# A change to a kernel

A Trainium2 kernel in raw Bass. Each change is traced through the code before it is run; then its result is given, and at the end why.

## The inputs

From the reference program:

~~~python
D_MODEL = 2048
BATCH = 1
SEQ = 256
DEPTH = 1
POOL_WINDOWS = (2, 4, 8, 16)
POOL_GROUPS = 4
POOL_WIDTH = D_MODEL // 2
POOL_GROUP_DIM = POOL_WIDTH // POOL_GROUPS
GLA_HEADS = 4
GLA_KEY_DIM = D_MODEL // 2
GLA_VALUE_DIM = D_MODEL
GLA_HEAD_K = GLA_KEY_DIM // GLA_HEADS
GLA_HEAD_V = GLA_VALUE_DIM // GLA_HEADS
GLA_GATE_RANK = 16
GLA_GATE_TAU = 16.0
GLA_CHUNK = 64
D_FF = -(-8 * D_MODEL // (3 * 256)) * 256
N_BRANCHES = 2
EPS = 1e-6
IN_SIZES = (POOL_WIDTH, GLA_KEY_DIM, GLA_KEY_DIM, GLA_VALUE_DIM, GLA_GATE_RANK, GLA_VALUE_DIM, N_BRANCHES * D_MODEL)
D_IN = sum(IN_SIZES)
DEPTH_2 = 2
MEM_TOKENS = 256
ROPE_THETA = 10000.0
Q_BLOCK = 128
MLA_HEADS = D_MODEL // 256
QK_NOPE_DIM = 128
QK_ROPE_DIM = 64
QK_HEAD_DIM = QK_NOPE_DIM + QK_ROPE_DIM
V_HEAD_DIM = 128
Q_LORA_RANK = D_MODEL // 4
KV_LORA_RANK = D_MODEL // 8
MLA_WIDTH = MLA_HEADS * V_HEAD_DIM
CONV_WIDTH = D_MODEL // 4
CONV_K = 3
MEM_HEADS = 4
MEM_HEAD_DIM = D_MODEL // 16
def setup_inputs(seed=0):
    out = dict(first_inputs(seed))
    for name, value in second_inputs(seed + 1).items():
        if name != "x":
            out[name + "_2"] = value
    return out
def setup_inputs(seed=0):
    import zlib
    import numpy as np
    out = dict(_drawn_inputs(seed))
    spreads = {}
    factors = {'b_branch_gates': 8.0,
     'q_norm_g_2': 8.0,
     'kv_norm_g_2': 8.0,
     'mem_norm_g_2': 8.0,
     'post_norm_g_2': 3.627}
    for name, (base, spread) in spreads.items():
        noise = np.random.default_rng([zlib.crc32(name.encode()), seed]).standard_normal(out[name].shape)
        drawn = base * np.exp(spread * noise) if base else spread * noise
        out[name] = __import__('jax').numpy.asarray(drawn.astype(out[name].dtype))
    for name, factor in factors.items():
        out[name] = (out[name] * factor).astype(out[name].dtype)
    return out
~~~

## The kernel

This version passes the check below. Parts that the changes do not touch are left out, as marked.

~~~python
from contextlib import ExitStack
import numpy as np
import concourse.bass as bass
from concourse import mybir
F32 = mybir.dt.float32
F32R = mybir.dt.float32r
I32 = mybir.dt.int32
ACT = mybir.ActivationFunctionType
ALU = mybir.AluOpType
AX = mybir.AxisListType
T = 256
DM = 2048
EPS = 1e-6
NRAW, NSPLIT, AHEAD = 6, 4, 3
LAST, NLAST = "o13", 8
# ... lines 16 to 19 left out
QK0 = 72
TWO_PI = 6.283185307179586
# ... lines 22 to 37 left out
def shape_constants():
# ... lines 39 to 54 left out
    for g, w in enumerate((2, 4, 8, 16)):
        for t in range(256):
            lo = max(t + 1 - w, 0)
# ... lines 58 to 63 left out
    def __init__(self, name, act, cols, kts, per=2, gain=None, swap=False, ev=("d", 2)):
        self.name, self.act, self.cols, self.kts, self.per = name, act, cols, list(kts), per
# ... lines 66 to 144 left out
        self.first, self.end, self.evac, self.slabs, self.slab_at = {}, {}, {}, [], []
# ... lines 146 to 189 left out
BETWEEN = ("mv1", "mk1")
ADDS, TURNS = (4, 6, 8, 11), 9
MEM_FROM, MEM_LOADS, MEM_SPLITS = ("d30", "o00"), ((-16, -15, 6, 10), (4, 5, 14, 20)), ((1, 5, 12, 16), (8, 12, 20, 26))
ROUNDS = ((56, 60, 63, 69), (70, 74, 77, 81), (96, 100, 103, 107), (118, 122, 125, 129), (140, 144, 147, 151),
# ... lines 194 to 201 stand in the diff
class Waits:
    def __init__(self, engine):
        self.engine, self.seen = engine, {}
    def wait_ge(self, sem, value):
        if self.seen.get(id(sem), 0) < value:
            self.seen[id(sem)] = value
            self.engine.wait_ge(sem, value)
class Memory:
    pass
def buffers(nc, ctx):
    m = Memory()
    base = 1152
    def at(name, shape, off, dt=F32):
        return nc.alloc_sbuf_tensor_at(name, shape, dt, offset=base + int(off * 1024))
# ... lines 216 to 219 left out
    m.pb = {i: ctx.enter_context(nc.psum_tensor(f"pb{i}", [128, 512], F32)) for i in (4, 5, 6, 7)}
# ... lines 221 to 235 left out
    m.xsq = at("xsq", [128, 16, T], RC)
    m.xsum = at("xsum", [128, T], 204.5)
    m.warm = at("warm", [128, 512], 180, F32R)
    m.hT = halves("hT", 16, RA, RA + 16)
    m.p_tm = at("p_tm", [128, 2, 1024], RB)
    m.dT = halves("dT", 8, RB + 16, RB + 24)
# ... lines 242 to 253 left out
    m.HQ = [at(f"hq{h}", [128, 2, 2, 128], RC + 8 * h + 4) for h in range(4)]
    m.HK = [at(f"hk{h}", [128, 2, 2, 128], RC + 8 * h + 6) for h in range(4)]
    m.oT = [halves(f"oT{h}", 4, RC + 8 * h, RC + 8 * h + 4) for h in range(4)]
    m.ring = ([at(f"stg{i}", [128, 2, 512], 180 + 4 * i) for i in range(2)]
              + [at(f"g2{i}", [128, 2, 512], 200.5 + 4 * i) for i in range(2)])
# ... lines 259 to 267 left out
    m.msq = at("msq", [128, 16, T], RC + 40)
# ... lines 269 to 276 left out
    m.memS = [[at(f"memS{n}{i}", [128, 4, T], o) for i, o in enumerate((first, 4.5))] for n, first in ((0, 196), (1, 208))]
    m.facc = at("facc", [128, 2, DM], RC + 16)
    m.FST = [at(f"fst{i}", [128, 2, 512], RC + 32 + 4 * i) for i in range(2)]
    m.fT = [halves("fT0", 12, RA, RA + 12), halves("fT1", 12, RC + 40, RC + 52)]
# ... lines 281 to 286 stand in the diff
    m.qT = [halves(f"qT{i}", 2, RC + 16 + 4 * i, RC + 18 + 4 * i) for i in range(2)]
    m.qTr = [halves(f"qTr{i}", 1, RC + 24 + 2 * i, RC + 25 + 2 * i) for i in range(2)]
    m.kT = [halves(f"kT{i}", 2, RC + 28 + 4 * i, RC + 30 + 4 * i) for i in range(2)]
    m.qmT = halves("qmT", 4, RC + 28, RC + 32)
# ... lines 291 to 323 left out
    def gcol(name, i):
        o = GAINS[name][0] + i
        return m.gain[:, o:o + 1]
    m.gcol = gcol
# ... lines 328 to 344 left out
    return next(i for i, (_, end) in enumerate(PIECES) if k < end)
# ... lines 346 to 361 left out
def sync_program(nc, s, m, a, cst, cpool, gains, out, p):
# ... lines 363 to 375 left out
    def load_x(i):
        k = slice(*PIECES[i])
        e.dma_start(m.xT[:, k, :], a["xT"][:, k, :]).then_inc(s[f"d_t{i}"], 16)
    def spread(dst, src):
        e.dma_start(dst[:, :], src.broadcast_to([128, DM])).then_inc(s["d_bc"], 16)
    def memory_again(n):
        for c in range(4):
            yield p.first[MEM_FROM[n]] + MEM_LOADS[n][c]
            if n:
                w.wait_ge(s["mm"], p.end["mv1"])
                w.wait_ge(s["yt_t"], 12)
            if c >= 2:
                w.wait_ge(s["mem_l"], 16 * n + 4 + 4 * (c - 1))
# ... lines 389 to 394 stand in the diff
        yield 13
        e.dma_start(m.wpool[:, :, :], a["w_pool"][0].rearrange("g (c p) d -> p (g c) d", p=128)).then_inc(s["d_wp"], 16)
        yield 30
        e.dma_start(m.wgu[:, :], a["w_gate_up"]).then_inc(s["d_wgu"], 16)
        for c in range(2):
            e.dma_start(m.BI[c][:, :], a["b_gate"][0:1, part(c)].broadcast_to([128, 512])).then_inc(s["d_bg"], 16)
        yield 50
        e.dma_start(m.cM[:, :], cst[:, C_M:C_M + 512]).then_inc(s["d_cm"], 16)
        e.dma_start(m.cMask[:, :], cst[:, C_MASK:C_MASK + 896]).then_inc(s["d_cm"], 16)
# ... lines 404 to 413 stand in the diff
        yield p.end["ya3"] + 1
        w.wait_ge(s["mm"], p.end["ya3"])
        spread(m.BC, a["norm_mix_post"])
        yield p.end["yb3"] + 1
        w.wait_ge(s["av_m"], 8)
# ... lines 419 to 422 left out
        for c in range(4):
            yield 483 + 3 * c
            w.wait_ge(s["mm"], p.end["yb3"])
            w.wait_ge(s["mix_t"], 2)
# ... lines 427 to 458 left out
    for half in range(2):
# ... lines 460 to 471 left out
        e.tensor_tensor(m.rs[name], m.var[name], m.neg_half, ALU.pow).then_inc(s["rstd"], 1)
    def last_part(dst, bc, loads):
        w.wait_ge(s["d_bc"], loads)
        for half in range(2):
            e.tensor_tensor(dst[:, half, part(3)], dst[:, half, part(3)], bc[:, part(3)], ALU.mult).then_inc(s["scl"], 1)
    inverse_root("x")
    for h in range(4):
        for half in range(2):
# ... lines 480 to 498 left out
    for half in range(2):
# ... lines 500 to 502 left out
def tensor_program(nc, s, m, p):
# ... lines 504 to 506 left out
    bank = {}
    def free(b):
        if b in bank:
            w.wait_ge(s[bank[b][0]], bank[b][1])
    def turn(b, j, src):
        w.wait_ge(s["d_id"], 16)
        for half in range(2):
            o = j * T + half * 128
            ins = e.transpose(pb[b][:, o:o + 128], src[half], ident[:, :])
        return ins
    def turn_pair(b, src, f0):
        for j in range(2):
            ins = turn(b, j, [src[:, half, (f0 + j) * 128:(f0 + j + 1) * 128] for half in range(2)])
        return ins
    def row_sums(at0, src, sem, value, done, stat):
# ... lines 522 to 525 left out
        for half in range(2):
            ins = e.matmul(pb[5][:, half:half + 1], src[:, half * 128:half * 128 + 128], m.ones, start=True, stop=True)
        ins.then_inc(s[done], 1)
        bank[5] = ("st_v", RS[stat])
    def pool(c):
        for i in range(2):
# ... lines 532 to 536 left out
            for f in range(2):
# ... lines 538 to 540 left out
                ins = e.matmul(pb[4 + i][:, o + 128:o + T], late, win[:, 1, 128:T], start=False, stop=True,
                               skip_group_check=True)
            ins.then_inc(s["pool_m"], 1)
        for i in range(2):
# ... lines 545 to 548 left out
            for f in range(2):
                o, cols = pb[4 + i][:, f * T:(f + 1) * T], slice(f * 128, (f + 1) * 128)
                for h in range(2):
                    (wh, wl), (dh, dl) = ([y[:, ft0 + h, :] for y in x] for x in (m.wpS, m.dT))
                    e.matmul(o, wh[:, cols], dh, start=(h == 0), stop=False)
                    e.matmul(o, wl[:, cols], dh, start=False, stop=False)
                    ins = e.matmul(o, wh[:, cols], dl, start=False, stop=(h == 1))
            ins.then_inc(s["pool_m"], 1)
            bank[4 + i] = ("paT_l", 2 * j + 2)
    def decay():
        for i in range(4):
            half, c = i // 2, i % 2
            b = 4 + i % 2
            yield DECAY[i]
            free(b)
            w.wait_ge(s["ev_d"], p.evac["g"])
            w.wait_ge(s["gu"], 2)
# ... lines 566 to 582 stand in the diff
        yield at0 + 2
        free(4)
        w.wait_ge(s["la_d"], 16)
        w.wait_ge(s["d_cm"], 32)
        for half in range(2):
            for ft in range(2):
                c0, o = h * 256 + ft * 128, half * 256 + ft * 128
                ins = e.matmul(pb[4][:, o:o + 128], m.la[:, half, c0:c0 + 128], m.cM[:, half * 128:half * 128 + 128],
                               start=True, stop=True)
        ins.then_inc(s["sc_m"], 1)
        bank[4] = ("g_c", 2 * h + 1)
        for i in range(2):
            yield at0 + 22 + i
            free(4 + i)
            w.wait_ge(s["e_m"], 16 * h + 16)
            for j in range(4):
                for ft in range(2):
                    ins = e.matmul(pb[4 + i][:, j * 128:j * 128 + 128], E[:, 4 * i + j, 0, ft, :], E[:, 4 * i + j, 1, ft, :],
                                   start=(ft == 0), stop=(ft == 1))
            ins.then_inc(s["lev_m"], 1)
            bank[4 + i] = ("at_d", 9 * h + 1 + 2 * i)
        yield at0 + 31
        w.wait_ge(s["at_d"], 9 * h + 9)
        w.wait_ge(s["ev_d"], p.evac[f"v{h}"])
        for half, of in ((0, ((0, 0),)), (1, ((2, 0), (1, 1)))):
            for i, (block, rows) in enumerate(of):
                for n, (x, y) in enumerate(((0, 0), (0, 1), (1, 0))):
                    ins = e.matmul(pb[4 + half][:, :], m.ATS[x][:, block, :], V[y][:, rows, :], start=(i == 0 and n == 0),
# ... lines 611 to 622 stand in the diff
            yield p.end[f"yb{c}"] + 5 + i
            free(6 + i)
            w.wait_ge(s["mix_d"], c + 1)
            turn_pair(6 + i, m.ring[2 * (c % 2)], 2 * i).then_inc(s["mix_t"], 1)
            bank[6 + i] = ("mix_l", 2 * c + i + 1)
    def mk_turns(l):
        for i in range(2):
            yield p.end[f"mk{l}"] + (2, 9)[l] + 2 * i
            free(6 + i)
            w.wait_ge(s["ev_a"], p.evac[f"mk{l}"])
            turn_pair(6 + i, m.MST[l], 2 * i).then_inc(s["mk_t"], 1)
            bank[6 + i] = ("mk_c", 2 * l + i + 1)
# ... lines 635 to 642 left out
    def lat_turns(l, name, n, at0):
        S = m.S2[S2_OF[name]]
# ... lines 645 to 652 left out
    def attention(l, r, which):
        idx = 2 * (6 * l + r)
        if which == 0:
# ... lines 656 to 658 left out
            if r < 2:
# ... lines 660 to 662 left out
                for ln in range(2):
                    h = 2 * r + ln
                    for qh in range(2):
# ... lines 666 to 668 left out
                        ins = e.matmul(o, m.qmT[1][:, h, qs], m.mkS[0][:, h, :], start=False, stop=True)
                    ins.then_inc(s["sc"], 1)
            else:
# ... lines 672 to 676 left out
                for ln in range(2):
                    for qh in range(2):
# ... lines 679 to 683 left out
                        ins = e.matmul(o, m.qTr[j][ln][:, 0, qs], m.kpeT[1][:, 0, :], start=False, stop=True)
                    ins.then_inc(s["sc"], 1)
        if which == 1:
            for ln in range(2):
                free(6 + ln)
                w.wait_ge(s["ex"], 2 * (idx + ln) + 2)
                for kk in range(2):
                    ins = turn(6 + ln, kk, [m.P[ln][:, qh, kk * 128:kk * 128 + 128] for qh in range(2)])
                ins.then_inc(s["pt_t"], 1)
                bank[6 + ln] = ("pt_c", idx + ln + 1)
        if which == 2:
            for ln in range(2):
                h = 2 * r + ln if r < 2 else 2 * (r - 2) + ln
                w.wait_ge(s["pt_c"], idx + ln + 1)
                for qh in range(2):
                    for kk in range(2):
                        v = m.mv[l][:, kk, h * 128:h * 128 + 128] if r < 2 else m.vt[:, kk, h, :]
                        ins = e.matmul(pb[4 + ln][:, qh * 128:qh * 128 + 128], m.PT[ln][:, kk, qh * 128:qh * 128 + 128], v,
# ... lines 702 to 710 left out
    def uq_turn(l, j):
        S = m.S2[S2_OF[f"uq{j}"]]
        free(6)
        w.wait_ge(s["ev_a"], p.evac[f"uq{l}{j}"])
        for f in range(2):
            ins = turn(6, f, [S[:, half, f * 192:f * 192 + 128] for half in range(2)])
        ins.then_inc(s["uq_t"], 1)
        bank[6] = ("uq_l", 4 * l + j + 1)
# ... lines 719 to 722 left out
        bank[7] = ("uqr_l", 2 * (4 * l + j + 1))
    def layer(l):
# ... lines 725 to 731 left out
        bank[7] = ("kp_l", l + 1)
# ... lines 733 to 762 left out
        for i in range(2):
            yield L + 171 + 2 * i
            free(6 + i)
            w.wait_ge(s["ev_d"], p.evac[f"xi{l}"])
            turn_pair(6 + i, m.S2[0], 2 * i).then_inc(s["u_t"], 1)
            bank[6 + i] = ("u_c", 2 * l + i + 1)
        for i in range(2):
            yield L + 186 + i
            free(6 + i)
            w.wait_ge(s["ev_d"], p.evac[f"gb{l}_"])
            turn_pair(6 + i, m.gates[2], 2 * i).then_inc(s["gb_t"], 1)
            bank[6 + i] = ("gbm", 2 * l + i + 1)
    def background():
        yield from row_sums(20, m.xsum, "xrd", 5, "xss", "x")
        yield from pool(0)
# ... lines 778 to 784 stand in the diff
        yield from mk_turns(0)
        yield from residual_turns(0, [p.end["wo3"] + 21 + i for i in range(8)])
        for l in range(2):
            yield from residual_turns(l + 1, [p.first[BETWEEN[l]] + TURNS + 2 * i for i in range(8)])
# ... lines 789 to 791 left out
    w.wait_ge(s["warm"], 1)
    for _ in range(9):
        e.matmul(pb[4][:, :], m.warm[:, 0:128], m.warm[:, :], start=True, stop=True)
# ... lines 795 to 797 left out
    for i, g in enumerate(p.groups):
# ... lines 799 to 802 left out
        for k in g.kts:
# ... lines 804 to 817 left out
            else:
                sem, value = ready(p, g.act, k, layer_of)
# ... lines 820 to 825 left out
            at0 = (n - p.slabs[j][2]) * g.n
            c = slice(at0, at0 + g.n)
            first, last = k == g.kts[0], k == g.kts[-1]
            if g.swap:
# ... lines 830 to 833 left out
                ins = e.matmul(o, hs, al[:, kk, :], start=False, stop=last)
            elif n == 0:
                for x, y, sem in ((ah, h, "hi"), (al, h, "hT_l"), (ah, l, "lo")):
                    w.wait_ge(s[sem], 1)
                    for half in range(2):
                        ins = e.matmul(acc[:, half, :], x[:, 0, half * 128:half * 128 + 128], y[:, c], start=(sem == "hi"),
                                       stop=False)
            elif g.name.startswith("ukv"):
# ... lines 842 to 847 left out
                for half in range(2):
# ... lines 849 to 851 left out
                    ins = e.matmul(o, al[:, kk, t], h[:, c], start=False, stop=last, skip_group_check=True)
            else:
                for half in range(1 if g.name == LAST else 2):
# ... lines 855 to 858 left out
                    ins = e.matmul(o, al[:, kk, t], h[:, c], start=False, stop=last)
# ... lines 860 to 875 left out
def scalar_program(nc, s, m, xT, lead, p):
    e = nc.scalar
    w = Waits(e)
    sq = [0]
    e.dma_start(m.lead[:, 0:16 + T], lead).then_inc(s["d_t0"], 16)
    for i in (1, 2):
        k = slice(*PIECES[i])
        e.dma_start(m.xT[:, k, :], xT[:, k, :]).then_inc(s[f"d_t{i}"], 16)
    w.wait_ge(s["nh"], 2)
    e.activation(m.first, m.ones, ACT.Copy).then_inc(s["sq0"], 1)
    def squares(src, into):
        n = 1
        for d in src.shape[1:]:
            n *= d
        if sq[0]:
            w.wait_ge(s["sq"], sq[0])
        sq[0] += 1
# ... lines 893 to 898 stand in the diff
            e.activation(dst[:, k0 + j, :], view(b)[:, j, :], ACT.Copy, scale=m.gcol(gname, g0 + j)).then_inc(s[sem], 1)
    def taken(i, name, dst, func=ACT.Copy, scale=None, n=512):
        acc = m.pm[p.groups.index(p.g[name]) % 2]
        w.wait_ge(s["mm"], p.end[name])
        for half in range(2):
            e.activation(dst[:, half, 0:n], acc[:, half, 0:n], func, scale=m.rs[scale][:, half:half + 1]
                         ).then_inc(s["ev_a"], 1)
    def out_squares(name, key, c):
        acc = m.pm[p.groups.index(p.g[name]) % 2]
        w.wait_ge(s["mm"], p.end[name])
        for half in range(2):
            squares(acc[:, half, :], m.ssq[key][:, half * 4 + c:half * 4 + c + 1])
    def out_last(name, dst):
        acc = m.pm[p.groups.index(p.g[name]) % 2]
        for half in range(2):
            e.activation(dst[:, half, part(3)], acc[:, half, :], ACT.Copy).then_inc(s["ev_a"], 1)
    def attention(l, r, which):
        idx = 2 * (6 * l + r)
        if which == 0:
            for ln in range(2):
                nb, ls = m.lane[ln][1], m.lane[ln][2]
                scale = 128.0 ** -0.5 if r < 2 else 192.0 ** -0.5
# ... lines 921 to 923 left out
                for qh in range(2):
                    e.activation(m.P[ln][:, qh, :], m.pb[4 + ln][:, qh * T:qh * T + T], ACT.Exp, bias=nb[:, qh:qh + 1],
                                 scale=scale, accum_out=ls[:, qh:qh + 1]).then_inc(s["ex"], 1)
# ... lines 927 to 935 left out
        before = {"uq0": ("kv_t", l + 1), "uq1": ("qm_t", 2 * l + 2), "uq2": ("uq_t", 4 * l + 2),
                  "uq3": ("uq_t", 4 * l + 3)}[key]
# ... lines 938 to 973 left out
    def memory_high(n, c):
# ... lines 975 to 981 left out
        for k in range(4):
            e.activation((m.memA, m.memB)[n][c // 2][0][:, c % 2 * 4 + k, :], m.memS[n][c % 2][:, k, :], ACT.Copy,
                         scale=m.gcol("mem1", 4 * c + k)).then_inc(s["mem_h"], 1)
# ... lines 985 to 990 left out
        for half in range(2):
# ... lines 992 to 1016 left out
        for half in range(2):
# ... lines 1018 to 1025 left out
        for half in range(2):
# ... lines 1027 to 1030 left out
        for half in range(2):
# ... lines 1032 to 1128 left out
    def background():
# ... lines 1130 to 1152 left out
        w.wait_ge(s["rstd"], RS["x"])
        taken(0, "p0", m.p_tm[:, :, part(0)], scale="x")
        yield from pooled(0)
        yield p.end["p1"]
        taken(0, "p1", m.p_tm[:, :, part(1)], scale="x")
        yield p.end["g"] - 6
        w.wait_ge(s["d_wgu"], 16)
        e.activation(m.wguS[:, :], m.wgu[:, :], ACT.Copy).then_inc(s["gu"], 1)
        yield p.end["g"]
        w.wait_ge(s["mm"], p.end["g"])
        e.activation(m.glrT[:, :], m.pm[0][0:96, 0, 0:T], ACT.Copy).then_inc(s["g_h"], 1)
        yield from pooled(1)
        for i in range(4):
            yield DECAY[i] + 3
            w.wait_ge(s["la_d"], 3 * i + 3)
            e.activation(m.latmp[:, i, :], m.latmp[:, i, :], ACT.Exp, scale=-1.0).then_inc(s["la_a"], 1)
# ... lines 1169 to 1175 stand in the diff
                yield DECAY[3] + 4
# ... lines 1177 to 1189 stand in the diff
            for half in range(2):
                e.activation(m.HV[h][0][:, half, :], acc[:, half, :], ACT.Copy, scale=m.rs["x"][:, half:half + 1]
                             ).then_inc(s["v_h"], 1)
            yield p.end[f"v{h}"] + 3
            w.wait_ge(s["sc_m"], h + 1)
            if h:
                w.wait_ge(s["sd"], 17 * h)
            G = m.pb[4][:, :].rearrange("p (h f t) -> p h f t", h=2, f=2)
            e.activation(m.G[:, 0:2, :, :], G, ACT.Copy).then_inc(s["g_c"], 1)
            w.wait_ge(s["g_c"], 2 * h + 1)
# ... lines 1200 to 1211 stand in the diff
            if h:
                w.wait_ge(s["av_m"], 2 * h)
            e.activation(m.ATS[0][:, :, :], m.AT[:, :, :], ACT.Copy).then_inc(s["a_h"], 1)
            yield p.end[f"v{h}"] + 32
# ... lines 1216 to 1227 stand in the diff
                e.activation(G[:, :, :], G[:, :, :], ACT.Sigmoid).then_inc(s["sig"], 1)
            for i in range(2):
                yield p.end[f"yb{c}"] + (6 if c == 3 else 11) + i
                w.wait_ge(s["av_m"], 8)
                if c == 3:
                    w.wait_ge(s["mix_t"], i + 1)
                else:
                    w.wait_ge(s["mx_r"], c + 1)
                e.activation(m.mixT[0][:, 4 * c + 2 * i:4 * c + 2 * i + 2, :],
                             view(6 + i) if c == 3 else m.turned[:, 2 * i:2 * i + 2, :], ACT.Copy).then_inc(s["mix_h"], 1)
                if c == 3:
                    w.wait_ge(s["rp"], 17 + 4 * i)
                    e.activation((m.sinT, m.cosT)[i][:, :, :], (m.rtmp[0][:, 1, :, :], m.rtmp[3][:, 0, :, :])[i], ACT.Sin
                                 ).then_inc(s["rp_a"], 1)
# ... lines 1242 to 1326 left out
def vector_program(nc, s, m, p):
# ... lines 1328 to 1330 left out
    def view(b, n=2):
        return m.pb[b][:, 0:n * T].rearrange("p (n t) -> p n t", t=T)
    def turn(src, at0, sem, written, value):
        yield at0
        w.wait_ge(s[written], value)
        for row in range(4):
            of = src[32 * row:32 * row + 32, :, :].rearrange("p h (k r c) -> p h k r c", r=4, c=32)
            for r in range(4):
                if r % 2 == 0:
                    yield at0 + 2 * row + r // 2
# ... lines 1341 to 1346 stand in the diff
                        ALU.subtract).then_inc(s[sem], 1)
    def low(b, dst, k0, n, after, value, sem):
        w.wait_ge(s[after], value)
        e.tensor_tensor(dst[1][:, k0:k0 + n, :], view(b, n), dst[0][:, k0:k0 + n, :].bitcast(F32), ALU.subtract
                        ).then_inc(s[sem], 1)
    def low_gain(b, dst, k0, gname, g0, after, value, sem):
        w.wait_ge(s["d_gain"], 16)
        w.wait_ge(s[after], value)
        for j in range(2):
            e.scalar_tensor_tensor(dst[1][:, k0 + j, :], view(b)[:, j, :], m.gcol(gname, g0 + j),
                                   dst[0][:, k0 + j, :].bitcast(F32), ALU.mult, ALU.subtract).then_inc(s[sem], 1)
    def variance(name, width, squares, four=True):
        src = m.ssq[name]
        w.wait_ge(s["sq"], squares)
        if four:
            e.tensor_reduce(m.sum[name], src.rearrange("p (h c) -> p h c", h=2), AX.X, ALU.add).then_inc(s["st_r"], 1)
            red[0] += 1
            w.wait_ge(s["st_r"], red[0])
            src = m.sum[name]
        e.tensor_scalar(m.var[name], src, 1.0 / width, EPS, ALU.mult, ALU.add).then_inc(s["st_v"], 1)
# ... lines 1367 to 1384 left out
        e.tensor_scalar(m.var[name], m.pb[5][:, 0:2], 1.0 / DM, EPS, ALU.mult, ALU.add).then_inc(s["st_v"], 1)
# ... lines 1386 to 1391 left out
        for half in range(2):
            e.tensor_tensor(dst[:, half, part(c)], acc[:, half, :], bc[:, part(c)], ALU.mult).then_inc(s["ev_d"], 1)
    def add(r, tag, src, cs):
        for half in range(2):
            e.scalar_tensor_tensor(m.X[:, half, cs], src[:, half, cs], m.rs[tag][:, half:half + 1], m.X[:, half, cs],
                                   ALU.mult, ALU.add).then_inc(s["xr"], 1)
    def last_halves():
        acc, src = banks(LAST), m.ssq["lay1"].rearrange("p (h c) -> p h c", h=2)
# ... lines 1400 to 1405 left out
        for half in range(2):
# ... lines 1407 to 1410 left out
            e.tensor_tensor(m.WO2[:, half, part(3)], acc[:, half, :], m.BC3[:, part(3)], ALU.mult).then_inc(s["ev_d"], 1)
# ... lines 1412 to 1458 left out
        e.tensor_tensor(v[0], x1, cb, ALU.mult).then_inc(s["rp"], 1)
        e.tensor_tensor(v[1], x2, sb, ALU.mult).then_inc(s["rp"], 1)
        e.tensor_tensor(v[2], x2, cb, ALU.mult).then_inc(s["rp"], 1)
        e.tensor_tensor(v[3], x1, sb, ALU.mult).then_inc(s["rp"], 1)
        w.wait_ge(s["rp"], first + 2)
        e.tensor_tensor(d1, v[0], v[1], ALU.subtract).then_inc(s["rp"], 1)
        w.wait_ge(s["rp"], first + 4)
        e.tensor_tensor(d2, v[2], v[3], ALU.add).then_inc(s["rp"], 1)
    def rope_tables():
# ... lines 1468 to 1484 left out
        rest, src = TWO_PI, an
        for i, bits in enumerate((8, 18, 29, 48)):
            c = float(np.floor(rest * 2.0 ** bits + 0.5) / 2.0 ** bits) if bits < 48 else float(np.float32(rest))
            rest -= c
            for part_of in (qh, ql):
                step(e.scalar_tensor_tensor, r, part_of, -c, src, ALU.mult, ALU.add)
                src = r
# ... lines 1492 to 1499 left out
    def attention(l, r, which):
        idx = 2 * (6 * l + r)
        scale = 128.0 ** -0.5 if r < 2 else 192.0 ** -0.5
# ... lines 1503 to 1540 left out
    def uq_rope(l, j):
        S = m.S2[S2_OF[f"uq{j}"]][:, :, 0:384].rearrange("p a (h d) -> p a h d", h=2)
# ... lines 1543 to 1563 left out
        e.tensor_copy(m.kpd[:, :, 64:128], m.kpd[:, :, 0:64]).then_inc(s["rp"], 1)
# ... lines 1565 to 1638 left out
        for half in range(2):
# ... lines 1640 to 1660 left out
    def diagonal(h):
        yield DECAY[3] + 11 if h == 0 else p.end[f"qk{h}"] + 8
        w.wait_ge(s["ev_a"], p.evac[f"qk{h}"])
        if h:
            w.wait_ge(s["at_d"], 9 * h)
        R, D = m.ring[h % 2], m.TMP[:, 0:4, :].rearrange("p (h a) t -> p h (a t)", h=2)
# ... lines 1667 to 1672 stand in the diff
        yield at0
        acc = banks(f"v{h}")
        if h >= 2:
            w.wait_ge(s["av_m"], 2 * h - 2)
        w.wait_ge(s["la_m"], 4)
        for half in range(2):
            w.wait_ge(s["v_h"], 2 * h + half + 1)
            e.scalar_tensor_tensor(m.HV[h][1][:, half, :], acc[:, half, :], m.rs["x"][:, half:half + 1],
                                   m.HV[h][0][:, half, :].bitcast(F32), ALU.mult, ALU.subtract).then_inc(s["ev_d"], 1)
        for n, (l, mm) in enumerate(WORKED):
            yield at0 + 4 + n
            w.wait_ge(s["g_c"], 2 * h + 2)
            if h:
                w.wait_ge(s["lev_m"], 2 * h)
            if l == 7:
                end, middle = (G[:, b, :, c:c + 1].broadcast_to([128, 2, 64]) for b, c in ((0, 0), (1, 63)))
                e.tensor_tensor(E[:, 7, 0, :, 0:64], end, G[:, 0, :, 0:64], ALU.subtract).then_inc(s["sd"], 1)
                w.wait_ge(s["sd"], 17 * h + DIFFS[0])
                e.tensor_tensor(E[:, 7, 0, :, 64:128], E[:, 0, 0, :, 64:128], end, ALU.add).then_inc(s["sd"], 1)
                e.tensor_copy(E[:, 7, 1, :, 0:64], G[:, 1, :, 0:64]).then_inc(s["sd"], 1)
                e.tensor_tensor(E[:, 7, 1, :, 64:128], G[:, 1, :, 64:128], middle, ALU.add).then_inc(s["sd"], 1)
                continue
            if l != 6:
                to = strided(G, 256 + mm - 1, (257, 2), (2 * mm, 128 // mm), (0, mm))
                e.tensor_tensor(key_columns(E, l, mm), to, woven(G, 256, mm), ALU.subtract).then_inc(s["sd"], 1)
            if l == 0:
                e.tensor_copy(query_columns(E, l, mm), woven(G, 0, mm)).then_inc(s["sd"], 1)
# ... lines 1700 to 1709 stand in the diff
                ke, qe = E[:, 7, 0, :, :], E[:, 7, 1, :, :]
            else:
                keys, queries = woven(m.HK[h], 0, mm), woven(m.HQ[h], 0, mm)
                ke, qe = key_columns(E, l, mm), query_columns(E, l, mm)
            if l == 6:
                e.tensor_copy(ke, keys).then_inc(s["e_m"], 1)
            else:
                e.tensor_tensor(ke, ke, keys, ALU.mult).then_inc(s["e_m"], 1)
            e.tensor_tensor(qe, qe, queries, ALU.mult).then_inc(s["e_m"], 1)
        n = 9 * h
        for i in range(2):
            yield at0 + 23 + i
            w.wait_ge(s["d_cm"], 32)
            w.wait_ge(s["lev_m"], 2 * h + i + 1)
            w.wait_ge(s["dg"], 2 * h + 2)
# ... lines 1725 to 1732 left out
        e.tensor_scalar(AT[:, 2, :], m.pb[5][:, 384:512], 1.0 / 16.0, None, ALU.mult).then_inc(s["at_d"], 1)
        w.wait_ge(s["at_d"], n + 2)
        e.tensor_reduce(m.AC[:, :], m.TMP[:, :, :].rearrange("p l t -> p t l"), AX.X, ALU.add).then_inc(s["at_d"], 1)
        yield at0 + 25
        for half in range(2):
# ... lines 1738 to 1740 left out
            w.wait_ge(s["at_d"], n + 5 + 2 * half)
            e.scalar_tensor_tensor(AT[:, half, :], m.ident[:, :], m.diag[:, half:half + 1], AT[:, half, :], ALU.mult, ALU.add
                                   ).then_inc(s["at_d"], 1)
        yield at0 + 28
        w.wait_ge(s["a_h"], h + 1)
        if h:
            w.wait_ge(s["av_m"], 2 * h)
        e.tensor_tensor(m.ATS[1][:, :, :], AT[:, :, :], m.ATS[0][:, :, :].bitcast(F32), ALU.subtract).then_inc(s["at_d"], 1)
        R = m.ring[2 + h % 2]
        for half in range(2):
            yield at0 + 32 + half
            w.wait_ge(s["sq"], SQ[f"h{h}"] - 1 + half)
            e.tensor_scalar(m.var[f"h{h}"][:, half:half + 1], m.ssq[f"h{h}"][:, half:half + 1], 1.0 / 512, EPS, ALU.mult,
                            ALU.add).then_inc(s["st_v"], 1)
            w.wait_ge(s["rstd"], RS[f"h{h}{half}"])
# ... lines 1756 to 1764 stand in the diff
            yield POOL[c] + 1 + i
            low(4 + i, m.dT, ft0, 2, "dT_h", j + 1, "dT")
        for i in range(2):
            ft0, j = 4 * c + 2 * i, 2 * c + i
            yield POOL[c] + 5 + i
            low_gain(4 + i, m.paT, ft0, "pool", ft0, "paT_h", 2 * j + 2, "paT_l")
    def decay():
        for i in range(4):
            half, c = i // 2, i % 2
            yield DECAY[i] + 1
            w.wait_ge(s["la_m"], i + 1)
            w.wait_ge(s["rstd"], RS["x"])
            w.wait_ge(s["d_bg"], 32)
            lo, tm = m.la[:, half, part(c)], m.latmp[:, i, :]
            e.scalar_tensor_tensor(tm, m.pb[4 + i % 2][:, :], m.rs["x"][:, half:half + 1], m.BI[c][:, :], ALU.mult, ALU.add
                                   ).then_inc(s["la_d"], 1)
            w.wait_ge(s["la_d"], 3 * i + 1)
# ... lines 1782 to 1787 stand in the diff
            w.wait_ge(s["la_a"], 4 + i + 1)
            e.tensor_tensor(lo, lo, m.latmp[:, i, :], ALU.subtract).then_inc(s["la_d"], 1)
    def background():
        w.wait_ge(s["d_t0"], 16)
        for k in range(16):
            yield k - 1 if k < 2 else k // 2
            w.wait_ge(s["hT_h"], k + 1)
            e.scalar_tensor_tensor(m.hT[1][:, k, :], m.xT[:, k, :], m.lead[:, k:k + 1], m.hT[0][:, k, :].bitcast(F32),
                                   ALU.mult, ALU.subtract).then_inc(s["hT_l"], 1)
        yield from squares_added(m.xsq, m.xsum, "xsq", "xrd", (11, 13, 14, 15, 16))
        yield 21
        token_variance("x", "xss")
        for i in range(2):
            yield POOL[0] - 3 + i
            w.wait_ge(s["wp_h"], i + 1)
            e.tensor_tensor(m.wpS[1][:, 4 * i:4 * i + 4, :], m.wpool[:, 4 * i:4 * i + 4, :],
                            m.wpS[0][:, 4 * i:4 * i + 4, :].bitcast(F32), ALU.subtract).then_inc(s["wp_l"], 1)
        yield from pooled(0)
        yield p.end["g"] - 4
        w.wait_ge(s["gu"], 1)
        e.tensor_tensor(m.wguS[32:64, :], m.wgu[32:64, :], m.wguS[32:64, :].bitcast(F32), ALU.subtract).then_inc(s["gu"], 1)
        yield p.end["g"] + 1
        w.wait_ge(s["g_h"], 1)
        e.tensor_tensor(m.glrT[64:96, :], m.pm[0][64:96, 0, 0:T], m.glrT[64:96, :].bitcast(F32), ALU.subtract
                        ).then_inc(s["ev_d"], 1)
        yield from pooled(1)
        yield from decay()
        for h in range(4):
            yield from diagonal(h)
            yield from head(h)
        for c in range(4):
            for br in range(2):
                name = f"g{'ab'[br]}{c}"
                yield p.end[name]
# ... lines 1822 to 1829 stand in the diff
            for br in range(2):
                name = f"y{'ab'[br]}{c}"
                yield p.end[name]
                acc, G = banks(name), m.ring[2 * (c % 2) + br]
                w.wait_ge(s["mm"], p.end[name])
                w.wait_ge(s["sig"], 2 * c + br + 1)
                e.tensor_tensor(G[:, :, :], acc[:, :, :], G[:, :, :], ALU.mult).then_inc(s["ev_d"], 1)
            yield p.end[f"yb{c}"] + 1
            G0, G1 = m.ring[2 * (c % 2)], m.ring[2 * (c % 2) + 1]
            w.wait_ge(s["ev_d"], p.evac[f"yb{c}"])
            e.tensor_tensor(G0[:, :, :], G0[:, :, :], G1[:, :, :], ALU.add).then_inc(s["mix_d"], 1)
# ... lines 1841 to 1934 left out
            e.tensor_tensor(l[:, 0:n], r[:, 0:n], h[:, 0:n].bitcast(F32), ALU.subtract).then_inc(s["lo"], 1)
# ... lines 1936 to 1960 left out
def layout(inputs):
    cols = {
# ... lines 1963 to 1998 left out
~~~

## The check

Each version is built for the chip and then run in the instruction-level simulator with its race detector on. The run must end, and the outputs must be finite and agree with the reference within bounds. A version can fail by a data race, a semaphore race, a deadlock, NaN or inf, wrong values, a read of memory that it has not written, or a refusal by the build. The simulator fills memory that was never written with NaN and refuses most reads of bytes that still belong to an earlier tile.

## Change 1, to the kernel above

~~~diff
--- before.py
+++ after.py
@@ -194,8 +194,8 @@
           (158, 162, 165, 169))
 UQ_N, UQ_R = (71, 91, 113, 135), (79, 95, 117, 139)
 S2_OF = {"ql": 0, "kv": 1, "qm": 0, "uq0": 1, "uq1": 0, "uq2": 0, "uq3": 0, "gc": 0}
-SEMAPHORES = """mm hi lo ev_a ev_d nh sq st_r st_v rstd scl sq0 warm xsq xrd xss msq mrd mss hT_h hT_l pool_m wp_h wp_l dT_h dT paT_h paT_l gu g_h la_m la_d la_a qk_t
-qk_c sc_m g_c sd sc_e e_m lev_m dg v_h at_d a_h av_m on_d oT_t oT_h oT_l sig mix_d mx_r mix_t mix_h mix_l mem_h mem_l rp rp_a xr xt_t
+SEMAPHORES = """mm hi lo ev_a ev_d nh sq st_r st_v rstd scl sq0 warm xsq xrd xss msq mrd mss hT_h hT_l pool_m wp_h wp_l dT_h dT paT_h paT_l gu g_h la_m la_d la_a zq zo d_zq d_zo
+qk_c sc_m g_c sd sc_e e_m lev_m dg v_h at_d a_h av_m on_d oT_h oT_l sig mix_d mx_r mix_t mix_h mix_l mem_h mem_l rp rp_a xr xt_t
 xt_h xt_l mk_t mk_c f_t f_h f_l fs_d sc mx ex rl pt_t pt_c pv ys yt_t y_h y_l ql_t ql_h ql_l kv_t kv_h kv_l kp_t kp_c qm_t
 qm_c qm_l mk_h mk_l kp_l uq_t uq_c uq_l uqr_t uqr_c uqr_l kv_s uk_c u_t u_c cv_d gb_t gbm c_h c_l half d_id d_t0 d_t1 d_t2 d_t3 d_t4 d_t5 d_t6 d_gain d_pm d_wp d_wgu d_bg
 d_cm d_bi0 d_bi1 d_bc d_pos d_m0 d_m1 d_m2 d_m3 d_x d_out""".split() + [f"raw{i}" for i in range(NRAW)]
@@ -281,6 +281,8 @@
     m.BC2 = at("BC2", [128, DM], RA + 24)
     m.xT3 = halves("xT3", 16, RB, RB + 16)
     m.turned = at("turned", [128, 4, T], 4.5)
+    m.squares = [at("sqq", [128, 4, 4, 2, 32], 8), at("sqo", [128, 4, 4, 2, 32], 214.5)]
+    m.across = at("across", [128, 4, 4, 2, 32], 218.5)
     m.yT = halves("yT", 16, RA, RA + 16)
     m.qlT = halves("qlT", 4, RA + 8, RA + 24)
     m.kvT = halves("kvT", 2, RA + 6, RA + 22)
@@ -389,6 +391,15 @@
             elif n == 0 and c == 1:
                 w.wait_ge(s["f_l"], 22)
             e.dma_start(m.memS[n][c % 2][:, :, :], a["memT"][:, 4 * c:4 * c + 4, :]).then_inc(s[f"d_m{c}"], 16)
+    def across(src, sem, at0, waits):
+        for a in range(4):
+            for r in range(4):
+                if r % 2 == 0:
+                    yield at0 + 2 * a + r // 2
+                for sm, value in waits:
+                    w.wait_ge(s[sm], value)
+                e.dma_start(m.across[32 * r:32 * r + 32, a, :, :, :], src[32 * a:32 * a + 32, r, :, :, :]
+                            ).then_inc(s[sem], 16)
     def background():
         yield 9
         e.dma_start(m.poolM[:, :, :, :].rearrange("p a g t -> p (a g t)"), cpool).then_inc(s["d_pm"], 16)
@@ -404,10 +415,18 @@
         b_br = a["b_branch_gates"][0]
         for n in range(8):
             c, br = n // 2, n % 2
+            if n == 0:
+                yield from across(m.squares[0], "d_zq", 72, [("zq", 1), ("la_m", 4)])
             if c == 0:
-                yield 76
+                yield 81
                 w.wait_ge(s["la_d"], 16)
             else:
+                if n == 2:
+                    for h in range(3):
+                        yield from across(m.squares[0], "d_zq", p.end[f"qk{h + 1}"] + 4,
+                                          [("zq", h + 2)] + ([("oT_l", 4 * h)] if h else [("qk_c", 3)]))
+                        yield from across(m.squares[1], "d_zo", p.end[f"v{h}"] + 47, [("zo", h + 1), ("qk_c", 3 * h + 6)])
+                    yield from across(m.squares[1], "d_zo", p.end["v3"] + 36, [("zo", 4), ("oT_l", 12)])
                 yield p.end[f"g{'ab'[br]}{c - 1}"] + 2
                 w.wait_ge(s["ev_d"], p.evac[f"g{'ab'[br]}{c - 1}"])
             e.dma_start(m.BI[br][:, :], b_br[br:br + 1, part(c)].broadcast_to([128, 512])).then_inc(s[f"d_bi{br}"], 16)
@@ -566,17 +585,6 @@
             e.matmul(pb[b][:, :], m.glrT[:, half * 128:half * 128 + 128], m.wguS[:, part(c)], start=True, stop=True
                      ).then_inc(s["la_m"], 1)
             bank[b] = ("la_d", 3 * i + 1)
-    def qk_turns(h):
-        for i in range(2):
-            yield (p.end[f"qk{h}"] + 8 if h else QK0) + 2 * i
-            free(6 + i)
-            w.wait_ge(s["ev_a"], p.evac[f"qk{h}"])
-            for j in range(2):
-                cols = slice((2 * i + j) * 128, (2 * i + j + 1) * 128)
-                blocks = [m.ring[h % 2][:, half, cols] for half in range(2)]
-                ins = turn(6 + i, j, blocks[::-1] if i else blocks)
-            ins.then_inc(s["qk_t"], 1)
-            bank[6 + i] = ("qk_c", 2 * h + i + 1)
     def head(h):
         V, E = m.HV[h], m.E
         at0 = p.end[f"v{h}"]
@@ -611,12 +619,6 @@
                                    stop=(block < 2 and n == 2))
             ins.then_inc(s["av_m"], 1)
         bank[4], bank[5] = ("on_d", 2 * h + 1), ("on_d", 2 * h + 2)
-        for i in range(2):
-            yield at0 + 36 + i
-            free(6 + i)
-            w.wait_ge(s["on_d"], 2 * h + 2)
-            turn_pair(6 + i, m.ring[2 + h % 2], 2 * i).then_inc(s["oT_t"], 1)
-            bank[6 + i] = ("oT_l", 4 * h + 2 * i + 2)
     def mix_turns():
         c = 3
         for i in range(2):
@@ -778,7 +780,6 @@
         yield from pool(1)
         yield from decay()
         for h in range(4):
-            yield from qk_turns(h)
             yield from head(h)
         yield from mix_turns()
         yield from row_sums(522, m.msum, "mrd", 5, "mss", "mem")
@@ -893,6 +894,12 @@
         e.activation(m.junk[:, 0:n], src, ACT.Square, accum_out=into).then_inc(s["sq"], 1)
     def view(b, n=2):
         return m.pb[b][:, 0:n * T].rearrange("p (n t) -> p n t", t=T)
+    def high_across(h):
+        for k in range(4):
+            w.wait_ge(s["d_zo"], 256 * h + 256)
+            e.activation(m.oT[h][0][:, k, :].rearrange("p (h a t) -> p h a t", h=2, a=4),
+                         m.across[:, :, k, :, :].rearrange("p a h t -> p h a t"), ACT.Copy, scale=m.gcol("gla", k)
+                         ).then_inc(s["oT_h"], 1)
     def high_gain(b, dst, k0, gname, g0, sem):
         w.wait_ge(s["d_gain"], 16)
         for j in range(2):
@@ -1169,7 +1176,7 @@
         for h in range(4):
             yield p.end[f"qk{h}"] if h else QK0 - 4
             if h >= 2:
-                w.wait_ge(s["qk_t"], 2 * h - 2)
+                w.wait_ge(s["zq"], h - 1)
                 w.wait_ge(s["dg"], 2 * h - 2)
             taken(0, f"qk{h}", m.ring[h % 2], scale="x")
             if h == 0:
@@ -1177,13 +1184,15 @@
                 for i in range(4):
                     w.wait_ge(s["la_a"], i + 1)
                     e.activation(m.latmp[:, i, :], m.latmp[:, i, :], ACT.Ln, bias=1.0).then_inc(s["la_a"], 1)
-            for i in range(2):
-                yield (p.end[f"qk{h}"] + 8 if h else QK0) + 1 + 2 * i
-                w.wait_ge(s["xrd"], 4)
-                w.wait_ge(s["pool_m"], 8)
-                w.wait_ge(s["qk_t"], 2 * h + i + 1)
-                e.activation((m.HQ, m.HK)[i][h][:, :, :, :].rearrange("p h f t -> p f h t"),
-                             view(6 + i).rearrange("p f (h t) -> p f h t", h=2), ACT.Copy).then_inc(s["qk_c"], 1)
+            yield p.end[f"qk{h}"] + 14 if h else QK0 + 11
+            w.wait_ge(s["xrd"], 4)
+            w.wait_ge(s["pool_m"], 8)
+            w.wait_ge(s["d_zq"], 256 * h + 256)
+            e.activation(m.HQ[h][:, :, :, :].rearrange("p h f (a t) -> p f h a t", a=4),
+                         m.across[:, :, 0:2, :, :].rearrange("p a f h t -> p f h a t"), ACT.Copy).then_inc(s["qk_c"], 1)
+            for half in range(2):
+                e.activation(m.HK[h][:, 1 - half, :, :].rearrange("p f (a t) -> p f a t", a=4),
+                             m.across[:, :, 2:4, half, :].rearrange("p a f t -> p f a t"), ACT.Copy).then_inc(s["qk_c"], 1)
             yield p.end[f"v{h}"]
             acc = m.pm[p.groups.index(p.g[f"v{h}"]) % 2]
             w.wait_ge(s["mm"], p.end[f"v{h}"])
@@ -1200,12 +1209,14 @@
             e.activation(m.G[:, 2, :, :], m.G[:, 0, :, :], ACT.Copy).then_inc(s["g_c"], 1)
             for n, (l, _) in enumerate(WORKED):
                 yield p.end[f"v{h}"] + 7 + n
+                if h and n == 4:
+                    high_across(h - 1)
                 w.wait_ge(s["sd"], 17 * h + DIFFS[l or 7])
                 X = m.E[:, l, 0:2, :, :] if l != 6 else m.E[:, l, 1:2, :, :]
                 e.activation(X, X, ACT.Exp).then_inc(s["sc_e"], 1)
             yield p.end[f"r{h}"]
             if h >= 2:
-                w.wait_ge(s["oT_t"], 2 * h - 2)
+                w.wait_ge(s["zo"], h - 1)
             taken(0, f"r{h}", m.ring[2 + h % 2], ACT.Silu, "x")
             yield p.end[f"v{h}"] + 27
             w.wait_ge(s["at_d"], 9 * h + 8)
@@ -1216,12 +1227,11 @@
             for half in range(2):
                 w.wait_ge(s["av_m"], 2 * h + half + 1)
                 squares(m.pb[4 + half][:, :], m.ssq[f"h{h}"][:, half:half + 1])
-            for i in range(2):
-                yield p.end[f"v{h}"] + 37 + i
-                w.wait_ge(s["oT_t"], 2 * h + i + 1)
-                high_gain(6 + i, m.oT[h][0], 2 * i, "gla", 2 * i, "oT_h")
         for c in range(4):
             for br in range(2):
+                if br == 1 and c == 0:
+                    yield p.end["v3"] + 46
+                    high_across(3)
                 yield p.end[f"g{'ab'[br]}{c}"] + 2
                 G = m.ring[2 * (c % 2) + br]
                 w.wait_ge(s["ev_d"], p.evac[f"g{'ab'[br]}{c}"])
@@ -1341,6 +1351,16 @@
                 to = m.turned[32 * r:32 * r + 32, :, :].rearrange("p k (h a t) -> p h k a t", h=2, a=4)
                 ins = e.transpose(to[:, :, :, row, :], of[:, :, :, r, :])
         ins.then_inc(s[sem], 1)
+    def turn_squares(i, src, sem):
+        e.transpose(m.squares[i][:, :, :, :, :].rearrange("p r k h t -> p k h r t"),
+                    src[:, :, :].rearrange("p h (k r c) -> p k h r c", k=4, r=4)).then_inc(s[sem], 1)
+    def low_across(h):
+        w.wait_ge(s["d_gain"], 16)
+        for k in range(4):
+            w.wait_ge(s["oT_h"], 4 * h + k + 1)
+            hi, lo = (x[:, k, :].rearrange("p (h a t) -> p h a t", h=2, a=4) for x in m.oT[h])
+            e.scalar_tensor_tensor(lo, m.across[:, :, k, :, :].rearrange("p a h t -> p h a t"), m.gcol("gla", k),
+                                   hi.bitcast(F32), ALU.mult, ALU.subtract).then_inc(s["oT_l"], 1)
     def low_turned(i, dst, k0, after, value, sem):
         w.wait_ge(s[after], value)
         e.tensor_tensor(dst[1][:, k0:k0 + 2, :], m.turned[:, 2 * i:2 * i + 2, :], dst[0][:, k0:k0 + 2, :].bitcast(F32),
@@ -1667,6 +1687,12 @@
         e.scalar_tensor_tensor(D, R[:, :, 0:256], 1.0 / 16.0, R[:, :, 256:512], ALU.mult, ALU.mult).then_inc(s["dg"], 1)
         w.wait_ge(s["dg"], 2 * h + 1)
         e.tensor_reduce(m.diag, D, AX.X, ALU.add).then_inc(s["dg"], 1)
+    def first_squares(h):
+        yield p.end[f"qk{h}"] + 3 if h else QK0 - 1
+        w.wait_ge(s["ev_a"], p.evac[f"qk{h}"])
+        if h:
+            w.wait_ge(s["d_zq"], 256 * h)
+        turn_squares(0, m.ring[h % 2], "zq")
     def head(h):
         at0 = p.end[f"v{h}"]
         E, AT, G = m.E, m.AT, m.G
@@ -1700,10 +1726,13 @@
             else:
                 since = strided(G, mm, (255, 2), (2 * mm, 128 // mm), (0, mm))
                 e.tensor_tensor(query_columns(E, l, mm), woven(G, 0, mm), since, ALU.subtract).then_inc(s["sd"], 1)
+        if h:
+            yield at0 + 12
+            low_across(h - 1)
         for n, (l, mm) in enumerate(WORKED):
             if n % 2 == 0:
                 yield at0 + 13 + n
-            w.wait_ge(s["qk_c"], 2 * h + 2)
+            w.wait_ge(s["qk_c"], 3 * h + 3)
             w.wait_ge(s["sc_e"], 8 * h + n + 1)
             if l == 7:
                 keys, queries = m.HK[h][:, 1, :, :], m.HQ[h][:, 1, :, :]
@@ -1756,9 +1785,13 @@
             w.wait_ge(s["ev_a"], p.evac[f"r{h}"])
             e.scalar_tensor_tensor(R[:, half, :], m.pb[4 + half][:, :], m.rs[f"h{h}"][:, half:half + 1], R[:, half, :],
                                    ALU.mult, ALU.mult).then_inc(s["on_d"], 1)
-        for i in range(2):
-            yield at0 + 37 + i
-            low_gain(6 + i, m.oT[h], 2 * i, "gla", 2 * i, "oT_h", 4 * h + 2 * i + 2, "oT_l")
+        if h < 3:
+            yield from first_squares(h + 1)
+        yield at0 + 36
+        w.wait_ge(s["on_d"], 2 * h + 2)
+        if h:
+            w.wait_ge(s["d_zo"], 256 * h)
+        turn_squares(1, R, "zo")
     def pooled(c):
         for i in range(2):
             ft0, j = 4 * c + 2 * i, 2 * c + i
@@ -1782,6 +1815,7 @@
             e.tensor_scalar(lo, tm, 0.0, None, ALU.min).then_inc(s["la_d"], 1)
             w.wait_ge(s["la_d"], 3 * i + 2)
             e.scalar_tensor_tensor(tm, lo, -2.0, tm, ALU.mult, ALU.add).then_inc(s["la_d"], 1)
+        yield from first_squares(0)
         for i in range(4):
             yield DECAY[3] + 6 + i
             lo = m.la[:, i // 2, part(i % 2)]
@@ -1822,8 +1856,7 @@
                 acc, G = banks(name), m.ring[2 * (c % 2) + br]
                 w.wait_ge(s["mm"], p.end[name])
                 w.wait_ge(s[f"d_bi{br}"], 16 * c + 16)
-                w.wait_ge(s["qk_t"], 8)
-                w.wait_ge(s["oT_t"], 8)
+                w.wait_ge(s["d_zq"], 1024)
                 for half in range(2):
                     e.scalar_tensor_tensor(G[:, half, :], acc[:, half, :], m.rs["x"][:, half:half + 1], m.BI[br][:, :],
                                            ALU.mult, ALU.add).then_inc(s["ev_d"], 1)
~~~

### Trace

Step 1. The hunks in order.
- SEMAPHORES: `qk_t` and `oT_t` go; `zq zo d_zq d_zo` come.
- `buffers`: two `squares` (`sqq` at 8, `sqo` at 214.5) and `across` (218.5), each [128,4,4,2,32] F32, 4 KiB.
- Sync: generator `across`, 16 DMAs per call; calls for the q/k and o turns; the `yield` before the first branch-gate `BI` loads moves from 76 to 81.
- Tensor: `qk_turns` and the `oT_t` turns removed, with their use of banks 6 and 7.
- Scalar: `high_across`; the ring waits become `zq`/`zo`; `HQ`/`HK` are read from `across`, 3 `qk_c` per head; `high_gain` for `oT` removed.
- Vector: `turn_squares`, `low_across`, `first_squares`; `low_gain` for `oT` removed; `qk_c` wait becomes `3 * h + 3`; the gate waits become `d_zq` 1024.

Step 2. Is the data movement right? `turn_squares` sends source (32a+i, h, k, 32r+j) to `squares` partition 32a+j, element [r,k,h,i]. The DMA puts `src[32a.., r]` at `across[32r.., a]`, so partition 32r+j holds [a,k,h,i]: feature 128k+32r+j, token 128h+32a+i. That is the full transpose. Both views have free shape (4,2,4,32), four free dims, and the moves stay within SBUF. `HK` writes block `1 - half`, which matches the removed `blocks[::-1]`. The map closes.

Step 3. Does `across` get overwritten early? Sync issues q0, then for h=0,1,2: q(h+1), o(h), and last o3.
- q1 waits `qk_c` 3: all three copies of head 0 are done.
- o0 waits `qk_c` 6: head 1 copied.
- q2 waits `oT_l` 4, o1 waits `qk_c` 9, q3 waits `oT_l` 8, o2 waits `qk_c` 12, o3 waits `oT_l` 12.

Each `oT_l` comes after `low_across` has waited on `oT_h` 4h+k+1, so both readers are covered, provided four `oT_l` arrive per head.

Step 4. Counts on the DMA semaphores. A call adds 16*16=256. Head h's consumer waits 256h+256, and the next call on that semaphore cannot be issued before this consumer has run, by Step 3. The total is full at each wait, which is the safe form the Trainium skill's DMA page ("DMA: Bandwidth & Descriptors") asks for. `turn_squares` on `squares[0]` waits `d_zq` 256h, and on `squares[1]` `d_zo` 256h; reuse is closed.

Step 5. Ring reuse. Scalar's `taken` of qk2 waits `zq` 1, the transpose of head 0, plus `dg` 2; r2 waits `zo` 1. Gates write rings 0 and 1 on the vector engine after its wait for `d_zq` 1024, whose DMAs waited `zq` 4; rings 2 and 3 are written from `ga1` on, after a `d_bi` wait for a `BI` load that sync issues behind its wait for `zo` 4. Nothing here stops the run.

Step 6. Space. `across` ends at 222.5 KiB plus 1152 B = 228,992 B, against 229,376 B active. `sqq` (8 to 12) meets `turned` (4.5 to 8.5) in half a KiB; the last read of `sqq` ends at `d_zq` 1024, which the gate loop awaits before `turned` is used for mixing. What else sits at 8 to 12 and 212 to 222.5 is in left-out lines, so no finding is drawn from it.

Step 7. Who still feeds `oT_h` and `oT_l`? Formerly each head gave four of each: two calls times j=0,1. Now:
- `high_across(h - 1)` runs inside scalar head h for h=1,2,3 (`if h and n == 4`), giving heads 0 to 2, so 12. Head 3 is added by `if br == 1 and c == 0: ... high_across(3)`, making 16.
- `low_across(h - 1)` runs under `if h:` at `at0 + 12`, for h=1,2,3, giving heads 0 to 2, so `oT_l` reaches 12.

Is there a `low_across(3)`? The vector tail of `head` ends in `turn_squares(1, R, "zo")`. The background goes from `yield from head(h)` straight to the gate loop. Its hunk shows `acc, G`, the `mm` and `d_bi` waits, `d_zq` 1024 and the two ops; the printed lines ahead of it hold only the loops, `name` and `yield p.end[name]`. Left-out vector lines are unchanged, and the name `low_across` is new, so none of them can call it. The hunk offsets (+33 before `first_squares(0)`, +34 at the gate hunk) leave no hidden added line. So `low_across(3)` never runs.

Step 8. What follows? `m.oT[3][1]` is never written under that name, and `oT_l` stops at 12. The `yb` groups contract over `oT`; the matmul `al[:, kk, t]` reads the low half, preceded by `sem, value = ready(p, g.act, k, layer_of)`. The body of `ready` is left out. In the version before, the low half of head 3 came from the vector engine with `oT_l` as its only increment, counting up to 16. That increment is the direct signal for a tensor read of it, so the passing, race-checked code likely waits on `oT_l` above 12 for head 3. That wait is never met after the change.

Step 9. Could anything release it? Scalar's `high_across(3)` needs `d_zo` 1024; o3 is issued after `zo` 4 and `oT_l` 12, so it completes, yet it raises only `oT_h`. The tensor engine stops in the first `y` group that takes head 3's features; the `mm` waits of vector and scalar for that group then starve, and so does the sync engine behind them.

Step 10. Does an earlier stop exist? Vector at the end of head 0 waits `ev_a` of qk1, which scalar produces after the squares of head 0, themselves after `av_m`. Sync waits `zq` 2 at `p.end["qk1"] + 4`, one step after the vector's yield at +3. No cycle is visible there. `low_across(0)` in head 1 waits `oT_h`, which scalar raises after `d_zo` 256, which o0 supplies after `qk_c` 6; this chain moves on.

Step 11. Weighing. The missing low half of head 3 is certain on every schedule. With the wait on `oT_l`, it shows as the tensor engine waiting for ever. Were the wait absent, it would be a read of bytes never written under that name, which is the lesser possibility. The hidden neighbours of the new buffers rank third. The forecast is a deadlock at the first product over head 3's features.

Verdict before the run: it deadlocks (chance of passing: 4 in 100).

### Result

The version was refused by the build.

~~~text
AssertionError: scalar_tensor_tensor: in0 lowers to [[1024, 128], [32, 2], [256, 4], [1, 32]], which has 3 free dimensions of more than one element; the compiler back end takes at most two besides the partition dimension (contiguous dimensions merge: slice or rearrange the operand so that they do, or issue one scalar_tensor_tensor per outer index) (the compiler back end: "ScalarTensorTensor instruction requires 2D or 3D inputs")
  line 1960, in vector_program: due = next(bg, p.steps + 1)
  line 1851, in background: yield from head(h)
  line 1731, in head: low_across(h - 1)
  line 1362, in low_across: e.scalar_tensor_tensor(lo, m.across[:, :, k, :, :].rearrange("p a h t -> p h a t"), m.gcol("gla", k),
~~~

## Trying a fix

The message says `in0` of `scalar_tensor_tensor` in `low_across` keeps three free dimensions where two are allowed. A row of `m.across` is 1024 elements per partition. At fixed `k`, the added view "p a h t -> p h a t" steps 32 over two halves, 256 over four `a` and 1 over 32 tokens, and none of these merge. One instruction per half leaves [256, 4] and [1, 32], so the repair splits there. The four `oT_l` increments per head must stay, so only the second half raises the count. Step 7 also found that `low_across(3)` is never called, leaving `oT_l` at 12. Scalar runs `high_across(3)` only after the sigmoid of `ga0`, so the call belongs after vector's `ga0` writes, before `gb0`; any earlier would form a cycle.

~~~diff
--- before.py
+++ after.py
@@ -1359,7 +1359,9 @@
         for k in range(4):
             w.wait_ge(s["oT_h"], 4 * h + k + 1)
-            hi, lo = (x[:, k, :].rearrange("p (h a t) -> p h a t", h=2, a=4) for x in m.oT[h])
-            e.scalar_tensor_tensor(lo, m.across[:, :, k, :, :].rearrange("p a h t -> p h a t"), m.gcol("gla", k),
-                                   hi.bitcast(F32), ALU.mult, ALU.subtract).then_inc(s["oT_l"], 1)
+            for half in range(2):
+                hi, lo = (x[:, k, half * 128:half * 128 + 128].rearrange("p (a t) -> p a t", a=4) for x in m.oT[h])
+                ins = e.scalar_tensor_tensor(lo, m.across[:, :, k, half, :], m.gcol("gla", k), hi.bitcast(F32),
+                                             ALU.mult, ALU.subtract)
+            ins.then_inc(s["oT_l"], 1)
     def low_turned(i, dst, k0, after, value, sem):
         w.wait_ge(s[after], value)
@@ -1852,4 +1854,7 @@
         for c in range(4):
             for br in range(2):
+                if br == 1 and c == 0:
+                    yield p.end["v3"] + 47
+                    low_across(3)
                 name = f"g{'ab'[br]}{c}"
                 yield p.end[name]
~~~

Each half now reads two free dimensions, and its output and third operand are contiguous runs of 128. `oT_l` again gains four per head and reaches 16, the increment following both halves in vector order. The new call waits for `oT_h` 16, which needs `ga0` and `d_zo` 1024, both ahead of it. The risk lies in what the refusal hid: left-out neighbours of `sqq`, `sqo` and `across`, and waits nobody has yet simulated. A pass is somewhat likelier than not. Chance of passing: 66 in 100.

The patched version deadlocked.

~~~text
DeadlockException: Deadlock detected!
simulate(): machine quiescent with 44 timeline(s) still parked — deadlock:
  core 0 I-14672: parked on SemWait { wait: SyncWait { sync_type: semaphore, id: 104, ant_name: Some("ev_d"), wait_mode: sem_ge_imm, wait_value: Some(11), wait_reg: None }, receive_overhead_ns: 8 }
  core 0 I-14674: parked on DeviceAcquire { device: Engine { engine: Activation, component: WAIT_STAGE }, role: OTHER, parts: DeviceParts { mask: 65535, mode: 0 } }
  core 0 I-18142: parked on SemWait { wait: SyncWait { sync_type: semaphore, id: 101, ant_name: Some("hi"), wait_mode: sem_ge_imm, wait_value: Some(129), wait_reg: None }, receive_overhead_ns: 7 }
  core 0 I-18144: parked on DeviceAcquire { device: Engine { engine: DVE, component: WAIT_STAGE }, role: OTHER, parts: DeviceParts { mask: 65535, mode: 0 } }
[cut]
~~~

### A second try, on top of the first

The refusal is gone; the first cause stood, and another fault shows that it hid. The message, cut after four timelines, has Activation waiting for `ev_d` 11 and DVE for `hi` 129. `ev_d` gets one from `glrT`, two from each of four heads and two from `ga0`: 11 is `ga0`. Scalar meets that wait at `p.end["ga0"] + 2`. The change removed scalar's tail at `p.end["v3"] + 37 + i`, which had kept it later, while vector's tail still holds `ga0` back until `at0 + 36`. If groups take 16 steps, likely from `QK0`, those are `v3` + 34 and + 36. Vector then needs a `hi` from blocked scalar before reaching `ga0`. The repair gives scalar back its `v3` + 38 ahead of this wait. Bringing vector forward instead would crowd the transpose behind `on_d`.

~~~diff
--- before.py
+++ after.py
@@ -1233,4 +1233,6 @@
                     yield p.end["v3"] + 46
                     high_across(3)
+                if br == 0 and c == 0:
+                    yield p.end["v3"] + 38
                 yield p.end[f"g{'ab'[br]}{c}"] + 2
                 G = m.ring[2 * (c % 2) + br]
~~~

Scalar again reaches the `ga0` wait at the step it had in the passing kernel, and vector writes `ga0` at `v3` + 36, two steps before. Afterwards the last `across` loads end at + 43, `high_across(3)` runs at + 46 and `low_across(3)` at + 47, so each wait follows its producer. The run had already passed all four heads. What remains are left-out neighbours of the three new buffers and later values; a pass is likelier than not. Chance of passing: 70 in 100.

The patched version passed the check.

The pass confirms that the wait for `ga0` now comes late enough. Beyond that wait's later step it gives up nothing of the change. That `low_across(3)` was needed is inferred from the code, with the body of `ready` left out; no run left it out alone. "The run had already passed all four heads" is false for vector: head 3's `turn_squares(1, R, "zo")` was still ahead. Sixteen steps per group was a guess at left-out lines, and that scalar raises `hi` was inferred without its printed line. The patched version was not run on a chip.

## Why change 1 failed

The operand limit is the compiler back end's, as the builder's message states it. The removed call of `low_gain` kept to it because it took `view(b)[:, j, :]`, a contiguous run.

The second fault turns on pacing: an engine that waits in its background also holds back its split of the weight slabs, so a producer's background step must be reachable with the slabs already split. Scalar's removed `oT` tail had kept that order.

The trace in hindsight. No step tested the operands of `low_across`. Step 2 wrote out "free shape (4,2,4,32), four free dims" for the transpose views and closed on the mapping of bytes alone; whether an instruction takes that many free dims was not asked. The printed shape of `across` and its view give the dims; the limit itself comes from the message.

Steps 7 and 8 found a real fault, the missing `low_across(3)`, which the patched version adds before the second gate group. Step 9 is false in "so it completes": in the first patched run scalar was held at `ga0` and vector had not raised `zo` 4, so the last load was not issued and `high_across(3)` did not run.

The deadlock that did show lay elsewhere. Step 11 placed it at the first product over head 3's features; the run stopped at `ga0`, before any `y` group. Step 10 looked for an earlier stop around the first heads, but did not compare the `yield` steps of scalar and vector after the removed tails of head 3. Step 6 is also wrong that everything else at 8 to 12 is in left-out lines: the printed `m.memS` puts its second buffers at 4.5, 4 KiB each, so they share the same half KiB with `sqq`.

To carry over. When a `scalar_tensor_tensor` is moved onto a permuted view, write each operand as step and count pairs, merge the dims that are contiguous, and count the remaining dims of more than one element: the builder's message allows two free dims for that instruction. When a change removes a paced block, compare the steps of every wait behind it with those of its producer on the other engine.
